# A change to a kernel

A Trainium2 kernel in raw Bass. Each change is traced through the code before it is run; then its result is given, and at the end why.

## The inputs

From the reference program:

~~~python
D_MODEL = 1024
BATCH = 1
SEQ = 512
DEPTH = 2
GRID_W = 64
CTX_LEN = 256
N_EVEN = (DEPTH + 1) // 2
N_ODD = DEPTH // 2
RMS_EPS = 1e-6
POOL_WIDTH = D_MODEL // 2
POOL_WINDOWS = (2, 4, 8, 16)
POOL_GROUP = POOL_WIDTH // len(POOL_WINDOWS)
HG_WIDTH = D_MODEL // 2
HG_HEAD_DIM = 128
HG_HEADS = HG_WIDTH // HG_HEAD_DIM
HG_CHUNK = 64
AB_IN = POOL_WIDTH + 5 * HG_WIDTH
AB_MIX = POOL_WIDTH + HG_WIDTH
ATT_HEAD_DIM = 128
ATT_HEADS = D_MODEL // ATT_HEAD_DIM
ATT_KV_HEADS = 2
ATT_GROUP = ATT_HEADS // ATT_KV_HEADS
ATT_IN = (ATT_HEADS + 2 * ATT_KV_HEADS) * ATT_HEAD_DIM
Q_BLOCK = 128
ROPE_THETA = 10000.0
FFN_HIDDEN = ((8 * D_MODEL + 3 * 256 - 1) // (3 * 256)) * 256
F32 = jnp.float32
N_A_LAYERS = DEPTH // 2
N_B_LAYERS = DEPTH - N_A_LAYERS
GATED_NORM_EPS = 1e-5
SSM_EXPAND = 2
SSM_D_INNER = SSM_EXPAND * D_MODEL
SSM_HEAD_DIM = 64
SSM_N_HEADS = SSM_D_INNER // SSM_HEAD_DIM
SSM_N_GROUPS = 8
SSM_D_STATE = 128
SSM_CONV = 4
SSM_CHUNK = 128
FFN_DIM = 2816
def setup_inputs(seed=0):
    out = dict(first_inputs(seed))
    for name, value in second_inputs(seed + 1).items():
        if name != "x":
            out[name + "_2"] = value
    return out
def setup_inputs(seed=0):
    import zlib
    import numpy as np
    out = dict(_drawn_inputs(seed))
    spreads = {}
    factors = {'norm_g': 2.796,
     'hg_lower': 8.0,
     'hg_onorm_g': 8.0,
     'att_qnorm_g': 8.0,
     'att_knorm_g': 8.0,
     'a_norm_2': 4.427,
     'ssm_conv_b_2': 4.906,
     'ssm_d_2': 200.0,
     'ssm_norm_2': 6.759,
     'kv_norm_2': 8.0,
     'b_norm_2': 8.0,
     'ffn_norm_2': 6.104}
    for name, (base, spread) in spreads.items():
        noise = np.random.default_rng([zlib.crc32(name.encode()), seed]).standard_normal(out[name].shape)
        drawn = base * np.exp(spread * noise) if base else spread * noise
        out[name] = __import__('jax').numpy.asarray(drawn.astype(out[name].dtype))
    for name, factor in factors.items():
        out[name] = (out[name] * factor).astype(out[name].dtype)
    return out
~~~

## The kernel

This version passes the check below. Parts that the changes do not touch are left out, as marked.

~~~python
import numpy as np
import concourse.bass as bass
from concourse import mybir
from contextlib import ExitStack
P = 128
D = 1024
ND = D // P
TL, TC = 512, 256
TA = TL + TC
HID = 2816
NH = HID // P
EPS = 1e-6
# ... lines 13 to 42 left out
def upto(taken, n, seed=0):
    return taken[0], taken[1] + n + seed
# ... lines 45 to 53 left out
def build(nc, xT, ctxT, cvec, vecs, cst, ada0n, ada0, ada1, w_ab_in, w_ab_out, w_pool, w_f0u, w_f0d, w_att_in, w_att_out,
# ... lines 55 to 58 left out
    with ctx:
# ... lines 60 to 69 left out
        K = 1024
# ... lines 71 to 93 left out
        ps = [two[i // 2][:, 512 * (i % 2):512 * (i % 2) + 512] for i in range(8)]
# ... lines 95 to 100 left out
        def arena(name, shape, off, dt=f32):
            return at(name, shape, A0 + off, dt)
# ... lines 103 to 133 left out
        def sig(eng, ins, taken, n=1):
            sent[taken] = sent.get(taken, 0) + n
            ins.then_inc(taken[0], n)
            eng.wait_ge(*upto(taken, sent[taken]))
# ... lines 138 to 161 left out
        class Gemm(Phase):
            def __init__(self, w, tiles, parts, kt, rhs, t=TL, ctx_rhs=None, ctx_from=0, evac_act=None, evac_dve=None,
                         peel=(), gate=None, gate_k=None, gate_c=None, rows=None, table=None, hi_act=False, side=None, gate_ctx=None,
# ... lines 165 to 171 left out
                self.evac_act, self.evac_dve, self.gate, self.gate_k, self.rows = evac_act, evac_dve, gate, gate_k, rows
# ... lines 173 to 189 left out
            def sp(self, sp):
                def turn(i, a):
                    for j in range(RAW):
# ... lines 193 to 195 left out
                        if self.rows:
                            self.rows.sp(sp, i, a, j)
                        self.side.sp(sp, i, j)
                self.loops(sp, turn)
            def pool(self, pool):
                def turn(i, a):
                    for j in range(RAW):
# ... lines 203 to 218 left out
                        nc.gpsimd.tensor_tensor(lo[:, 0:self.kt], w_raw[j][:, 0:self.kt], hi[:, 0:self.kt].bitcast(f32), ALU.subtract).then_inc(split_done, 1)
# ... lines 220 to 290 left out
            def dve(self, dve):
# ... lines 292 to 294 left out
                elif self.rows:
                    self.loops(dve, lambda i, a: self.rows.dve(dve, i, a))
# ... lines 297 to 307 left out
        class OutGemm(Phase):
# ... lines 309 to 339 left out
            def pool(self, pool):
                for c in range(ND * self.parts):
# ... lines 342 to 348 left out
                    nc.gpsimd.tensor_tensor(lo, raw, hi.bitcast(f32), ALU.subtract).then_inc(split_done, 1)
# ... lines 350 to 458 left out
        class AddGainTail(AddTail):
# ... lines 460 to 467 left out
            def rest(self, g, dve, k):
                dve.wait_ge(*upto(self.hi, k + 1))
                nc.vector.tensor_tensor(h_lo[:, k], g.out(k), h_hi[:, k].bitcast(f32), ALU.subtract).then_inc(mm_free, 1)
            def dve(self, g, dve, t):
                if t:
                    self.rest(g, dve, t - 1)
# ... lines 474 to 476 left out
                if t == ND - 1:
                    self.rest(g, dve, t)
# ... lines 479 to 538 left out
        class NormAddGainTail(NormAddTail):
# ... lines 540 to 563 left out
            def dve_end(self, dve):
                dve.wait_ge(*upto(self.rstd_ready, 1))
                for k in range(ND + 2):
# ... lines 567 to 571 left out
                    if k >= 2:
                        dve.wait_ge(*upto(self.hi, k - 1))
                        nc.vector.scalar_tensor_tensor(h_lo[:, k - 2], x[:, k - 2], self.next_gain(k - 2), h_hi[:, k - 2].bitcast(f32), ALU.mult, ALU.subtract).then_inc(self.lo[0], 1)
# ... lines 575 to 650 left out
        class Apply(Phase):
# ... lines 652 to 660 left out
            def dve(self, dve):
# ... lines 662 to 664 left out
                for k in range(self.nt + 1):
# ... lines 666 to 668 left out
                    if k >= 1:
# ... lines 670 to 672 left out
                        if self.shift:
                            ins = nc.vector.scalar_tensor_tensor(self.lo(q), src, self.shift(q), hi, ALU.add, ALU.subtract)
                        else:
                            ins = nc.vector.tensor_tensor(self.lo(q), src, hi, ALU.subtract)
# ... lines 677 to 737 left out
        class AdaTurns:
            def __init__(self, rows, first, per, until):
                self.rows, self.first, self.per, self.until = rows, first, per, until
            def sp(self, sp, i, a, j):
                pair = RAW * i + j - 3
                if 0 <= pair < RAW * self.until:
                    for q in range(2):
                        self.rows.load(sp, self.first + 2 * pair + q, q)
            def dve(self, dve, i, a, part=0, parts=1):
                if a < self.until:
                    for q in range(part * self.per // parts, (part + 1) * self.per // parts):
                        self.rows.chunk(dve, self.first + self.per * i + q, (self.rows.m0 + self.first) // 2 + (self.per // 2) * i + q // 2, q % 2)
# ... lines 750 to 810 left out
        class CtxNormSide(Side):
# ... lines 812 to 834 left out
            def dve(self, dve, t, q):
                if t == 2:
                    dve.wait_ge(*upto(self.c_rstd, 1))
                    for k in range(ND + 1):
                        if k < ND:
                            sig(nc.vector, nc.vector.scalar_tensor_tensor(cn_wk[k % 2][:], xc[:, k], self.gain(k), rstd_c[:], ALU.mult, ALU.mult), self.scaled)
                        if k >= 1:
                            dve.wait_ge(*upto(self.hi, k))
                            sig(nc.vector, nc.vector.scalar_tensor_tensor(ch_lo[:, k - 1], cn_wk[(k - 1) % 2][:], self.shift(k - 1), ch_hi[:, k - 1].bitcast(f32), ALU.add, ALU.subtract), self.lo)
        h_lat_lo = arena("h_lat_lo", [P, ND, TL], 98 * K, f32r)
        class LatChainSide(Side):
# ... lines 846 to 854 left out
            def dve(self, dve, i, q):
# ... lines 856 to 869 left out
                if 17 <= h < 21:
                    for k in (2 * (h - 17), 2 * (h - 17) + 1):
                        dve.wait_ge(*upto(self.hi, k + 1))
                        sig(nc.vector, nc.vector.scalar_tensor_tensor(h_lat_lo[:, k], self.place(k), self.shift(k), h_hi[:, k].bitcast(f32), ALU.add, ALU.subtract), self.lo)
# ... lines 874 to 899 left out
        class CtxChainSide(Side):
# ... lines 901 to 906 left out
            def dve_first(self, dve):
# ... lines 908 to 915 left out
                for k in range(ND + 1):
                    if k < ND:
                        sig(nc.vector, nc.vector.scalar_tensor_tensor(w[k % 2], xc[:, k], self.gain(k), rstd_c[:], ALU.mult, ALU.mult), self.norm)
                    if k >= 1:
                        dve.wait_ge(*upto(self.hi, k))
                        sig(nc.vector, nc.vector.scalar_tensor_tensor(c_lo[:, k - 1], w[(k - 1) % 2], self.shift(k - 1), c_hi[:, k - 1].bitcast(f32), ALU.add, ALU.subtract), self.lo)
# ... lines 922 to 1056 left out
        class HgPrep(Phase):
            def __init__(self):
                super().__init__()
                self.val = loaded(2)
                self.diff, self.lb = cnt.take("lb_diff", 1), cnt.take("lb_ready", 1)
# ... lines 1062 to 1066 left out
            def dve(self, dve):
                sig(nc.vector, nc.vector.tensor_tensor(small[:, 24:32], V("hg_lower", 0, 8), V("hg_lower", 8, 8), ALU.subtract), self.diff)
                dve.wait_ge(self.lb[0], self.lb[1] + 1)
                vstep(nc.vector.tensor_scalar(omlv, lbv, -1.0, 1.0, ALU.mult, ALU.add))
            def act(self, act):
                act.wait_ge(self.diff[0], self.diff[1] + 1)
                sig(nc.scalar, nc.scalar.activation(lbv, small[:, 24:32], ACT.Sigmoid), self.lb)
        class Windows:
# ... lines 1075 to 1077 left out
            def dve(self, g, dve, turn):
# ... lines 1079 to 1084 left out
                for w in (2 * turn, 2 * turn + 1):
# ... lines 1086 to 1098 left out
                    nc.vector.scalar_tensor_tensor(u[:, CTX], s_ctx, 0.5 / half, u[:, CTX], ALU.mult, ALU.subtract)
                    sig(nc.vector, nc.vector.scalar_tensor_tensor(u[:, LAT], s_lat, 0.5 / half, u[:, LAT], ALU.mult, ALU.subtract), self.ready)
# ... lines 1101 to 1113 left out
        class Hgrn(Phase):
            def __init__(self, gate, windows):
# ... lines 1116 to 1129 left out
                for h in range(n + 1):
                    t = h - 1
                    def use(slot, *what):
                        self.place[what] = slot
                        self.uses.append(what)
# ... lines 1135 to 1170 left out
            def ready(self, *use):
                return upto(self.in_ps, self.signalled.index(use) + 1)
            def freed(self, what, h, i=0):
                if what == "diag":
                    return upto(self.diag, h + 1)
                if what == "v":
                    return upto(self.v_read, h + 1)
                if what == "level":
                    return upto(self.masked, 5 * h + i + 1) if i < 5 else upto(self.blocks, 2 * h + i - 4)
                if what == "k":
                    return upto(self.k_read, 2 * h + i + 1)
                if what == "kv":
                    return upto(self.chained, h + 1)
                if what == "o":
                    return upto(self.o_read, h + 1)
                if what == "sum":
                    return upto(self.sum_read, h + 1)
                return upto(self.pool_lo, self.pool_at.index(h) + 1)
# ... lines 1189 to 1193 left out
            def pe(self, pe):
                pe.wait_ge(*self.gate)
                def open_slot(*use):
                    at_ = self.uses.index(use)
# ... lines 1198 to 1234 left out
                def tail_o(t, part):
# ... lines 1236 to 1240 left out
                    for c in range(3 * part, 3 * part + 3):
                        dst = self.chunks("o", t)[:, c]
                        states = [(d, self.order(d).index(c) - 1) for d in range(2) if self.order(d).index(c)]
# ... lines 1244 to 1356 left out
            def dve(self, dve):
# ... lines 1358 to 1387 left out
                def rest(t):
                    dve.wait_ge(*upto(self.mix_hi, t + 1))
                    nc.vector.tensor_tensor(mix_lo[4 + t][:], z[:, 11 + 4 * t], mix_hi[4 + t][:].bitcast(f32), ALU.subtract).then_inc(self.mix_lo[0], 1)
# ... lines 1391 to 1395 left out
                def pool_lo(g):
                    dve.wait_ge(*upto(self.pool_hi, self.pool_at.index(g) + 1))
                    nc.vector.scalar_tensor_tensor(mix_lo[g][:], self.slot("pool", g)[:, 0:TA], V("pool_scale", g),
                                                   mix_hi[g][:].bitcast(f32), ALU.mult, ALU.subtract).then_inc(self.pool_lo[0], 1)
# ... lines 1400 to 1419 left out
                for h in range(HEADS + 1):
                    t = h - 1
                    if h < HEADS:
# ... lines 1423 to 1427 left out
                        if t >= 1:
                            rest(t - 1)
                        step(h, 1)
                        mask(h, 1)
                    else:
                        rest(t - 1)
# ... lines 1434 to 1454 left out
                rest(HEADS - 1)
# ... lines 1456 to 1470 left out
        class Swiglu:
# ... lines 1472 to 1487 left out
            def dve(self, g, dve, i, a):
                for q in range(2):
# ... lines 1490 to 1494 left out
                    nc.vector.tensor_tensor(self.hid(self.lo_buf, i, q), val, self.hid(self.hi_buf, i, q).bitcast(f32),
                                            ALU.subtract).then_inc(mm_free, 2)
# ... lines 1497 to 1618 left out
        class NextGain(Side):
# ... lines 1620 to 1635 left out
            def dve(self, dve, i, n):
                if (i, n) != (2, 3):
                    return
                for k in range(ND):
                    dve.wait_ge(*upto(self.hi, k + 1))
                    nc.vector.tensor_tensor(h_lo[:, k], ps[4 + k % 2][:], h_hi[:, k].bitcast(f32), ALU.subtract).then_inc(self.lo[0], 1)
# ... lines 1642 to 1692 left out
        class Attention(Phase):
# ... lines 1694 to 1703 left out
            def col(self, u, what):
                i = 32 + 4 * (u % 4) + ("max", "neg", "sum", "inv").index(what)
                return small[:, i:i + 1]
            def pe(self, pe):
                def scores(u):
                    head = self.heads[u // 4]
                    if u >= 2:
                        pe.wait_ge(*upto(self.p_exp, u - 1))
                    for keys, a, w in head["keys"]:
                        last = nc.tensor.matmul(two[u % 2][:, a:a + w], head["q"][u % 4], keys, start=True, stop=True)
                    last.then_inc(self.qk[0], 1)
                def turned(u):
                    pe.wait_ge(*upto(self.p_normed, u + 1))
                    for g in range(2):
                        if u >= 1:
                            pe.wait_ge(*upto(self.pt_copied, 2 * u + g - 1))
                        for c in range(4 * g, 4 if g == 0 else 6):
                            last = nc.tensor.transpose(ps[4 + g][:, c % 4 * P:(c % 4 + 1) * P], s_buf[u % 4][:, c * P:(c + 1) * P], ident[:])
                        last.then_inc(self.pt[0], 1)
                def values(h, quarter):
                    if quarter == 0:
                        if h == 0:
                            pe.wait_ge(*self.tokens.done)
                        if h >= 2:
                            pe.wait_ge(*upto(self.lo, h - 1))
                        pe.wait_ge(*upto(self.pt_copied, 8 * h + 8))
                    for c in ((0, 1), (2,), (3, 4), (5,))[quarter]:
                        last = nc.tensor.matmul(ps[6 + h % 2][:], self.heads[h]["values"][c], pt_buf[h % 2][:, c], start=c == 0, stop=c == 5)
                    if quarter == 3:
                        last.then_inc(self.pv[0], 1)
                nq = len(self.heads)
                for u in range(self.n + 6):
                    if u % 16 == 0 and u < self.n:
                        pe.wait_ge(*upto(self.rope.roped, nq + u // 16 + 1))
                    if 0 <= u - 2 < self.n:
                        turned(u - 2)
                    if u < self.n:
                        scores(u)
                    if u == 0:
                        self.tokens.turn(pe)
                    if u >= 6:
                        values((u - 6) // 4, (u - 6) % 4)
            def dve(self, dve):
                for u in range(self.n + 7):
                    if 0 <= u - 1 < self.n:
                        m = u - 1
                        dve.wait_ge(*upto(self.p_exp, m + 1))
                        sig(nc.vector, nc.vector.reciprocal(self.col(m, "inv"), self.col(m, "sum")), self.p_inv)
                        p = s_buf[m % 4][:]
                        nc.vector.tensor_scalar(p, p, self.col(m, "inv"), None, ALU.mult).then_inc(self.p_normed[0], 1)
                    if u < self.n:
                        dve.wait_ge(*upto(self.qk, u + 1))
                        sig(nc.vector, nc.vector.tensor_reduce(self.col(u, "max"), two[u % 2][:, 0:6 * P], AX.X, ALU.max), self.row_max)
                        sig(nc.vector, nc.vector.tensor_scalar(self.col(u, "neg"), self.col(u, "max"), -SCALE, None, ALU.mult), self.neg_max)
                    if u >= 10 and (u - 10) % 4 == 0:
                        h = (u - 10) // 4
                        dve.wait_ge(*upto(self.hi, h + 1))
                        nc.vector.tensor_tensor(self.heads[h]["lo"], ps[6 + h % 2][:], self.heads[h]["hi"].bitcast(f32), ALU.subtract).then_inc(self.lo[0], 1)
            def act(self, act):
                for u in range(self.n + 6):
                    if 0 <= u - 2 < self.n:
                        m = u - 2
                        h, n = m // 4, m % 4
                        if h >= 2 and n == 0:
                            act.wait_ge(*upto(self.pv, h - 1))
                        for g in range(2):
                            c0, c1 = 4 * g, 4 if g == 0 else 6
                            act.wait_ge(*upto(self.pt, 2 * m + g + 1))
                            nc.scalar.copy(pt_buf[h % 2][:, c0:c1, n * P:(n + 1) * P],
                                           ps[4 + g][:, 0:(c1 - c0) * P].rearrange("p (j t) -> p j t", j=c1 - c0)).then_inc(self.pt_copied[0], 1)
                    if u < self.n:
                        act.wait_ge(*upto(self.neg_max, u + 1))
                        if u >= 4:
                            act.wait_ge(*upto(self.pt, 2 * (u - 4) + 2))
                        nc.scalar.activation(s_buf[u % 4][:], two[u % 2][:, 0:6 * P], ACT.Exp, bias=self.col(u, "neg"), scale=SCALE,
                                             accum_out=self.col(u, "sum")).then_inc(self.p_exp[0], 1)
                    if u >= 9 and (u - 9) % 4 == 0:
                        h = (u - 9) // 4
                        act.wait_ge(*upto(self.pv, h + 1))
                        nc.scalar.copy(self.heads[h]["hi"], ps[6 + h % 2][:]).then_inc(self.hi[0], 1)
        kv = arena("kv", [P, 12, TL], 32 * K)
        q2 = arena("q2", [P, 24, TL], 56 * K)
        v2 = arena("v2", [P, 24, P], 104 * K)
        o2_hi = [arena(f"o2_hi{h}", [P, TL], (56 + 2 * h) * K, f32r) for h in range(8)]
        o2_lo = [arena(f"o2_lo{h}", [P, TL], (72 + 2 * h) * K, f32r) for h in range(8)]
        d_band, d_mask = arena("d_band", [P, 1024], 116 * K), arena("d_mask", [P, 256], 120 * K)
        band_r, mask2_r = arena("band_r", [P, 1024], 116 * K, f32r), arena("mask2_r", [P, 256], 120 * K, f32r)
        d_p = [arena(f"d_p{i}", [P, 1024], 4 * K * i) for i in range(4)]
        d_pt = [arena(f"d_pt{i}", [P, 8, P], (16 + 4 * i) * K) for i in range(2)]
# ... lines 1793 to 1799 stand in the diff
                super().__init__()
                self.product, self.tokens, self.early, self.val = product, tokens, early, loaded(2)
                n, u = 8, 16
                self.masks = cnt.take("lc_hi", 2)
                self.qk, self.row_max, self.neg_max = cnt.take("qk_in_ps", u), cnt.take("row_max", u), cnt.take("neg_max", u)
                self.p_exp, self.p_ln, self.lse = cnt.take("p_exp", u), cnt.take("hg_k_read", u), cnt.take("lc_norm", u)
                self.p_inv, self.p_normed = cnt.take("p_inv", u), cnt.take("p_normed", u)
                self.pt, self.pt_copied, self.pv = cnt.take("pt_in_ps", 2 * u), cnt.take("pt_copied", 2 * u), cnt.take("pv_in_ps", u)
                self.far, self.rows, self.bounded, self.weight = cnt.take("hg_v_read", n), cnt.take("hg_o_ready", n), cnt.take("hg_chained", n), cnt.take("hg_rstd", n)
                self.diff, self.mixed = cnt.take("hg_stepped", 2 * n), cnt.take("hg_gated", n)
                self.hi, self.lo = cnt.take("att_hi", n), cnt.take("att_lo", n)
                self.done = upto(self.lo, n)
# ... lines 1812 to 1818 stand in the diff
                    a, w = CST[name]
                    sp.dma_start(dst[:], cst[:, a:a + w]).then_inc(phase_in, 16)
            def pe(self, pe):
                def scores(u):
                    h, dst = u // 2, two[u % 2]
                    if u >= 2:
                        pe.wait_ge(*upto(self.p_exp, u - 1))
                    for b in range(2):
                        m = mask2_r[:].unsqueeze(1).to_broadcast([P, 2, 256]) if u % 2 else band_r[:, 512 * b:512 * b + 512]
                        nc.tensor.matmul(dst[:, 512 * b:512 * b + 512], ident_r[:], m, start=True, stop=False)
                        for n in (2 * b, 2 * b + 1):
                            for e in range(2 if u % 2 else 1):
                                if u % 2:
                                    q, k, w = q2[:, 8 * (e + 1) + h], kv[:, 2 * (e + 1) + h // 4, n * P:(n + 1) * P], P
                                elif n:
                                    q, k, w = q2[:, h], kv[:, h // 4, (n - 1) * P:(n + 1) * P], 256
                                else:
                                    q, k, w = q2[:, h], kv[:, h // 4, 0:P].unsqueeze(1).to_broadcast([P, 2, P]), 256
                                last = nc.tensor.matmul(dst[:, 256 * n + P * e:256 * n + P * e + w], q[:, n * P:(n + 1) * P], k, start=False,
                                                        stop=n % 2 == 1 and P * e + w == 256)
                    last.then_inc(self.qk[0], 1)
                def turned(u):
                    pe.wait_ge(*upto(self.p_normed, u + 1))
                    blocks = self.blocks(u)
                    for g in range(2):
                        if u >= 1:
                            pe.wait_ge(*upto(self.pt_copied, 2 * u + g - 1))
                        for j, (n, e) in enumerate(blocks[4 * g:4 * g + 4]):
                            last = nc.tensor.transpose(ps[4 + g][:, j * P:(j + 1) * P], d_p[u % 4][:, 256 * n + P * e:256 * n + P * e + P], ident[:])
                        last.then_inc(self.pt[0], 1)
                def values(u):
                    h, dst = u // 2, ps[6 + u % 2]
                    if u == 0:
                        pe.wait_ge(*self.tokens.done)
                    if u >= 2:
                        pe.wait_ge(*(upto(self.bounded, h) if u % 2 else upto(self.diff, 2 * h - 1)))
                    blocks = self.blocks(u)
                    for j, (n, e) in enumerate(blocks):
                        if j % 4 == 0:
                            pe.wait_ge(*upto(self.pt_copied, 2 * u + j // 4 + 1))
                        v = v2[:, (2 * (e + 1) + h // 4) * 4 + n] if u % 2 else v2[:, h // 4 * 4 + n - 1 + e]
                        last = nc.tensor.matmul(dst[:, n * P:(n + 1) * P], v, d_pt[u % 2][:, j], start=e == 0 or (n, 0) not in blocks, stop=e == 1)
                    last.then_inc(self.pv[0], 1)
                def spread(h):
                    pe.wait_ge(*upto(self.lse, 2 * h + 2))
                    pe.wait_ge(*upto(self.far, h + 1))
                    for n in range(4):
                        nc.tensor.matmul(ps[7][:, n * P:(n + 1) * P], self.col(2 * h, "lse")[:, n:n + 1].to_broadcast([P, P]), ident[:], start=n == 0, stop=False)
                    for c in range(4):
                        last = nc.tensor.matmul(ps[7][:, :].rearrange("p (i r) -> p r i", r=4)[:, c], self.col(2 * h + 1, "lse")[:, c:c + 1].to_broadcast([P, P]),
                                                ident[:], start=False, stop=c == 3)
                    last.then_inc(self.rows[0], 1)
                pe.wait_ge(*upto(self.masks, 2))
                for u in range(16 + 3):
                    if u < 2:
# ... lines 1874 to 1901 stand in the diff
                        sig(nc.vector, nc.vector.reciprocal(self.col(m, "inv"), self.col(m, "sum")), self.p_inv)
                        p = d_p[m % 4][:, :].rearrange("p (n k) -> p n k", n=4)
                        nc.vector.tensor_tensor(p, p, self.col(m, "inv").unsqueeze(2).to_broadcast([P, 4, 256]), ALU.mult).then_inc(self.p_normed[0], 1)
# ... lines 1905 to 1925 stand in the diff
                nc.scalar.copy(band_r[:], d_band[:]).then_inc(self.masks[0], 1)
                nc.scalar.copy(mask2_r[:], d_mask[:]).then_inc(self.masks[0], 1)
                for u in range(16 + 5):
                    if 0 <= u - 2 < 16:
                        m = u - 2
                        if m >= 2:
                            act.wait_ge(*upto(self.pv, m - 1))
                        for g in range(2):
                            e = 4 if m % 2 or g == 0 else 3
                            act.wait_ge(*upto(self.pt, 2 * m + g + 1))
                            nc.scalar.copy(d_pt[m % 2][:, 4 * g:4 * g + e], ps[4 + g][:, 0:e * P].rearrange("p (j t) -> p j t", j=e)).then_inc(self.pt_copied[0], 1)
                    h = (u - 5) // 2
                    if u % 2 == 1 and 0 <= h < 8:
                        act.wait_ge(*upto(self.bounded, h + 1))
                        astep(nc.scalar.activation(d_w[:], d_w[:], ACT.Exp))
                        astep(nc.scalar.activation(d_w[:], d_w[:], ACT.Ln, bias=ones[:, 0:1]))
                        nc.scalar.activation(d_w[:], d_w[:], ACT.Exp, scale=-1.0).then_inc(self.weight[0], 1)
                    if u < 16:
# ... lines 1944 to 1950 stand in the diff
                        sig(nc.scalar, ins, self.p_exp)
                        nc.scalar.activation(self.col(u, "ln"), self.col(u, "sum"), ACT.Ln).then_inc(self.p_ln[0], 1)
                    if 0 <= u - 2 < 16 and u % 2 == 1:
                        m = u - 2
                        act.wait_ge(*upto(self.pv, m + 1))
                        if m >= 5:
                            act.wait_ge(*upto(self.mixed, (m - 5) // 2 + 1))
                        nc.scalar.copy(d_far[m // 2 % 2][:].rearrange("p (i r) -> p r i", r=4), ps[7][:, :].rearrange("p (r i) -> p r i", r=4)).then_inc(self.far[0], 1)
                    if u % 2 == 1 and 0 <= h < 8:
                        act.wait_ge(*upto(self.mixed, h + 1))
                        act.wait_ge(*upto(self.qk, 2 * h + 2))
                        nc.scalar.copy(o2_hi[h][:], d_out[h % 2][:]).then_inc(self.hi[0], 1)
        zx = arena("zx", [P, 48, TL], 32 * K)
        c_acc = [at(f"c_acc{i}", [P, TL], o_xc + 2 * K * i) for i in range(2)]
        class SsmConv:
            def __init__(self, tail):
                self.tail, self.scaled = tail, cnt.take("scaled", 32)
                self.first, self.tap, self.out = cnt.take("conv_first", 32), cnt.take("conv_tap", 2 * 32), cnt.take("conv_out", 32)
            def act(self, g, act, i, a):
                for n in range(4):
                    act.wait_ge(self.scaled[0], self.scaled[1] + 4 * i + n + 1)
                    dst = zx[:, bass.ds(16 + 4 * i + n, 1)].rearrange("p o t -> p (o t)")
                    t = 4 * i + n
                    col = lambda j: vec[:, bass.ds(VEC["conv_w"][0] + 32 * j + t, 1)]
                    nc.scalar.activation(c_acc[n % 2][:], g.out(n), ACT.Identity, scale=col(3)).then_inc(self.first[0], 1)
                    act.wait_ge(mm_free, NBANK + g.tile0 + 4 * i + n + 1)
                    nc.scalar.activation(dst, c_acc[n % 2][:], ACT.Silu, bias=vec[:, bass.ds(VEC["conv_b"][0] + t, 1)]).then_inc(self.out[0], 1)
                    g.side.act(act, i, n)
            def dve(self, g, dve, i, a):
                if a == 0:
                    dve.wait_ge(*self.tail.done)
                for n in range(4):
                    dve.wait_ge(chunk_done, g.tile(i, n))
                    nc.vector.tensor_tensor(g.out(n), g.out(n), rstd[:], ALU.mult).then_inc(self.scaled[0], 1)
                    t = 4 * i + n
                    acc = c_acc[n % 2]
                    dve.wait_ge(self.first[0], self.first[1] + t + 1)
                    for e, j in enumerate((2, 1, 0)):
                        w, back = vec[:, bass.ds(VEC["conv_w"][0] + 32 * j + t, 1)], 3 - j
                        if e:
                            dve.wait_ge(self.tap[0], self.tap[1] + 2 * t + e)
                        ins = nc.vector.scalar_tensor_tensor(acc[:, back:TL], g.out(n)[:, 0:TL - back], w, acc[:, back:TL], ALU.mult, ALU.add)
                        ins.then_inc(mm_free if j == 0 else self.tap[0], 1)
                    g.side.dve(dve, i, n)
        b_tok = arena("b_tok", [P, 4, P], 32 * K)
        x_dt = [arena("x_dt0", [P, 4, 256], 34 * K), at("x_dt1", [P, 4, 256], o_xc)]
        x_dd = arena("x_dd", [P, 4, 256], 38 * K)
        s_cb = arena("s_cb", [P, 4, P], 42 * K)
        s_w = [arena(f"s_w{i}", [P, 4, P], (44 + 2 * i) * K) for i in range(4)]
        s_prev = arena("s_prev", [P, 4, 256], 52 * K)
        s_e = [arena(f"s_e{i}", [P, TL], (56 + 2 * i) * K) for i in range(2)]
        s_out = [arena(f"s_out{i}", [P, TL], (60 + 2 * i) * K) for i in range(2)]
        z_gate = [arena(f"z_gate{i}", [P, TL], (132 + 2 * i) * K) for i in range(4)]
        z_sig = [arena(f"z_sig{i}", [P, TL], (140 + 2 * i) * K) for i in range(2)]
        g_rstd = arena("g_rstd", [P, TL], 144 * K)
        p_acc = arena("p_acc", [P, TL], 32 * K)
        p_sq = [arena(f"p_sq{i}", [P, TL], (34 + 2 * i) * K) for i in range(2)]
        s_pair = arena("s_pair", [P, 4, 64], 128 * K, f32r)
        s_tok = arena("s_tok", [P, 3, 4, NSH], 129 * K)
        s_cd = arena("s_cd", [P, 4, NSH], 130 * K + 512)
        sel = arena("sel", [P, NSH], 131 * K, f32r)
        cs_two = at("cs_two", [P, TL], o_xc + 4 * K, f32r)
        ec_two = at("ec_two", [P, TL], o_xc + 6 * K, f32r)
        d_dt = arena("d_dt", [NSH, TL], 112 * K)
        d_cs = arena("d_cs", [NSH, TL], 114 * K)
        d_ec = arena("d_ec", [NSH, TL], 116 * K)
        d_t = [arena(f"d_t{i}", [NSH, TL], (118 + 2 * i) * K) for i in range(3)]
        mask_r = at("mask_r", [P, P], made["mods0"][0] + 512, f32r)
        dtw = arena("dtw", [P, ND, NSH], 128 * K)
        dtw_hi = arena("dtw_hi", [P, ND, NSH], 124 * K, f32r)
        dtw_lo = arena("dtw_lo", [P, ND, NSH], 125 * K, f32r)
        ssm_hi = [arena(f"ssm_hi{k}", [P, TL], (32 + 32 + 2 * k) * K, f32r) for k in range(16)]
        ssm_lo = [arena(f"ssm_lo{k}", [P, TL], (96 + 16 * (k % 2) + 2 * (k // 2)) * K, f32r) for k in range(16)]
        class DtSide(Side):
            def __init__(self, gate):
                self.gate, self.val = gate, loaded(2)
                self.dtw_hi, self.dtw_lo = cnt.take("lc_hi", 1), cnt.take("lc_lo", 1)
                self.dt_in_ps, self.dt_pos, self.dt_act = cnt.take("hg_half_read", 1), cnt.take("lc_norm", 1), cnt.take("hg_k_ready", 3)
                self.cs_hi, self.cs_lo, self.sel = cnt.take("hg_mix_hi", 2), cnt.take("hg_mix_lo", 2), cnt.take("lc_folded", 1)
                self.dt_dve, self.dt_turned, self.dt_tok = cnt.take("hg_gated", 5), cnt.take("lc_sum", 1), cnt.take("hg_k_read", 3)
# ... lines 2031 to 2086 left out
            def dve(self, dve, i, n):
# ... lines 2088 to 2092 left out
                if (i, n) == (0, 0):
                    dve.wait_ge(*upto(self.dtw_hi, 1))
                    nc.vector.tensor_tensor(dtw_lo[:, :, :], dtw[:, :, :], dtw_hi[:, :, :].bitcast(f32), ALU.subtract).then_inc(self.dtw_lo[0], 1)
# ... lines 2096 to 2116 left out
                if (i, n) == (2, 2):
# ... lines 2118 to 2125 left out
                    sig(nc.vector, nc.vector.tensor_tensor(e[:, :].rearrange("p (c t) -> p c t", c=4), v[:, :, CH - 1:CH].to_broadcast([NSH, 4, CH]), v,
                                            ALU.subtract), self.dt_dve)
                if (i, n) == (3, 1):
# ... lines 2129 to 2132 left out
                    for q, (src, both) in enumerate(((d_cs, cs_two), (d_ec, ec_two))):
                        dve.wait_ge(*upto(self.cs_hi, q + 1))
                        nc.vector.tensor_tensor(both[NSH:2 * NSH, :], src[:], both[0:NSH, :].bitcast(f32), ALU.subtract).then_inc(self.cs_lo[0], 1)
        class Ssd(Phase):
# ... lines 2137 to 2161 left out
            def pool(self, pool):
                def split(m):
# ... lines 2164 to 2169 left out
                    nc.gpsimd.tensor_tensor(lo, raw, hi.bitcast(f32), ALU.subtract).then_inc(split_done, 1)
# ... lines 2171 to 2374 left out
            def dve(self, dve):
# ... lines 2376 to 2392 left out
                def rest(g):
                    for t in range(2):
                        dve.wait_ge(*upto(self.hi, 2 * g + t + 1))
                        nc.vector.tensor_tensor(ssm_lo[2 * g + t][:], s_out[t][:], ssm_hi[2 * g + t][:].bitcast(f32), ALU.subtract).then_inc(self.lo[0], 1)
# ... lines 2397 to 2417 left out
                for g in range(NG):
# ... lines 2419 to 2433 left out
                    if g:
                        rest(g - 1)
# ... lines 2436 to 2461 left out
                rest(NG - 1)
        class ConvFfn:
# ... lines 2464 to 2483 left out
            def dve(self, g, dve, i, a):
                if a == 0:
                    dve.wait_ge(*self.tail.done)
                for q in range(2):
# ... lines 2488 to 2504 left out
                    nc.vector.tensor_tensor(self.hid(hid_lo, i, q), gate, self.hid(hid_hi, i, q).bitcast(f32), ALU.subtract).then_inc(mm_free, 2)
# ... lines 2506 to 2565 left out
        gm = Gemm(w_ab_in, 24, 1, 8, hrhs, ctx_rhs=crhs, evac_act=z_evac_act, peel=(1, 2, 3, 4, 5), gate_k=ap.tile_ready, gate_c=apc.tile_ready, rows=turns0,
# ... lines 2567 to 2645 left out
        gm = product(r, OutGemm(w_o, 1, 8, lambda k: (o2_hi[k][:], o2_lo[k][:]), r, k_gate=lambda k: upto(at_.lo, k + 1), banks=(4, 5, 7, 3)))
# ... lines 2647 to 2673 left out
def tables():
# ... lines 2675 to 2680 left out
    inv = 10000.0 ** (-np.arange(32, dtype=np.float32) / np.float32(32))
    pos = [(t // 64).astype(np.float32), (t % 64).astype(np.float32)]
    ang = [p[None, :] * inv.astype(np.float32)[:, None] for p in pos]
# ... lines 2684 to 2772 left out
~~~

## The check

Each version is built for the chip and then run in the instruction-level simulator with its race detector on. The run must end, and the outputs must be finite and agree with the reference within bounds. A version can fail by a data race, a semaphore race, a deadlock, NaN or inf, wrong values, a read of memory that it has not written, or a refusal by the build. The simulator fills memory that was never written with NaN and refuses most reads of bytes that still belong to an earlier tile.

## Change 1, to the kernel above

~~~diff
--- before.py
+++ after.py
@@ -1793,7 +1793,7 @@
         d_far = [arena(f"d_far{i}", [P, TL], (24 + 2 * i) * K) for i in range(2)]
         d_out = [arena(f"d_out{i}", [P, TL], (28 + 2 * i) * K) for i in range(2)]
         d_w = arena("d_w", [P, TL], 122 * K)
-        d_col = arena("d_col", [P, 4, 6, 4], 124 * K)
+        d_col = arena("d_col", [P, 8, 6, 4], 132 * K)
         ident_r = at("ident_r", [P, P], made["mods0"][0], f32r)
         class Dilated(Phase):
             def __init__(self, product, tokens, early):
@@ -1812,7 +1812,7 @@
             def blocks(self, u):
                 return [(n, e) for n in range(4) for e in range(2) if u % 2 or n or e]
             def col(self, u, what):
-                return d_col[:, u % 4, ("max", "neg", "sum", "inv", "ln", "lse").index(what)]
+                return d_col[:, u % 8, ("max", "neg", "sum", "inv", "ln", "lse").index(what)]
             def sp(self, sp):
                 sp.wait_ge(*self.early)
                 for name, dst in (("band", d_band), ("dilated", d_mask)):
@@ -1874,28 +1874,25 @@
                         pe.wait_ge(mm_free, NBANK + self.product.tile0 + self.product.tiles - 2 + 2 * u)
                     if 0 <= u - 2 < 16:
                         turned(u - 2)
+                    if u < 16:
+                        scores(u)
                     if u % 2 == 0 and u >= 4:
                         spread((u - 4) // 2)
-                    if u < 16:
-                        scores(u)
                     if 0 <= u - 2 < 16:
                         values(u - 2)
             def dve(self, dve):
                 def maximum(u):
                         dve.wait_ge(*upto(self.qk, u + 1))
-                        if u >= 4:
-                            dve.wait_ge(*upto(self.p_ln, u - 3))
+                        if u >= 8:
+                            dve.wait_ge(*upto(self.p_ln, u - 7))
                             if u % 2 == 0:
-                                dve.wait_ge(*upto(self.rows, u // 2 - 1))
+                                dve.wait_ge(*upto(self.rows, u // 2 - 3))
                         sig(nc.vector, nc.vector.tensor_reduce(self.col(u, "max"), two[u % 2][:, :].rearrange("p (n k) -> p n k", n=4), AX.X, ALU.max), self.row_max)
                         sig(nc.vector, nc.vector.tensor_scalar(self.col(u, "neg"), self.col(u, "max"), -SCALE, None, ALU.mult), self.neg_max)
+                def rest(h):
+                    dve.wait_ge(*upto(self.hi, h + 1))
+                    nc.vector.tensor_tensor(o2_lo[h][:], d_out[h % 2][:], o2_hi[h][:].bitcast(f32), ALU.subtract).then_inc(self.lo[0], 1)
                 for u in range(16 + 5):
-                    h = (u - 4) // 2
-                    if u % 2 == 0 and 0 <= h < 8:
-                        dve.wait_ge(*upto(self.far, h + 1))
-                        if h >= 2:
-                            dve.wait_ge(*upto(self.hi, h - 1))
-                        sig(nc.vector, nc.vector.tensor_tensor(d_out[h % 2][:], d_far[h % 2][:], ps[6][:], ALU.subtract), self.diff)
                     if 0 <= u - 1 < 16:
                         m = u - 1
                         dve.wait_ge(*upto(self.p_exp, m + 1))
@@ -1905,21 +1902,26 @@
                         dve.wait_ge(*upto(self.p_ln, m + 1))
                         a, b = ("ln", "neg") if m % 2 else ("neg", "ln")
                         nc.vector.tensor_tensor(self.col(m, "lse"), self.col(m, a), self.col(m, b), ALU.subtract).then_inc(self.lse[0], 1)
+                    h = (u - 4) // 2
+                    if u % 2 == 0 and 0 <= h < 8:
+                        dve.wait_ge(*upto(self.far, h + 1))
+                        nc.vector.tensor_tensor(d_out[h % 2][:], d_far[h % 2][:], ps[6][:], ALU.subtract).then_inc(self.diff[0], 1)
+                    if u < 16:
+                        maximum(u)
                     if u % 2 == 0 and 0 <= h < 8:
                         dve.wait_ge(*upto(self.rows, h + 1))
                         if h >= 1:
                             dve.wait_ge(*upto(self.diff, 2 * h))
                         nc.vector.tensor_scalar(d_w[:], ps[7][:], 40.0, None, ALU.min).then_inc(self.bounded[0], 1)
-                    if u < 16:
-                        maximum(u)
+                        if h:
+                            rest(h - 1)
                     h = (u - 5) // 2
                     if u % 2 == 1 and 0 <= h < 8:
                         dve.wait_ge(*upto(self.weight, h + 1))
                         dve.wait_ge(*upto(self.diff, 2 * h + 1))
                         sig(nc.vector, nc.vector.tensor_tensor(d_out[h % 2][:], d_out[h % 2][:], d_w[:], ALU.mult), self.diff)
                         nc.vector.tensor_tensor(d_out[h % 2][:], d_far[h % 2][:], d_out[h % 2][:], ALU.subtract).then_inc(self.mixed[0], 1)
-                        dve.wait_ge(*upto(self.hi, h + 1))
-                        nc.vector.tensor_tensor(o2_lo[h][:], d_out[h % 2][:], o2_hi[h][:].bitcast(f32), ALU.subtract).then_inc(self.lo[0], 1)
+                rest(7)
             def act(self, act):
                 nc.scalar.preload_act_table_set(LN_EXP)
                 act.wait_ge(phase_in, self.val)
@@ -1944,7 +1946,8 @@
                         act.wait_ge(*upto(self.neg_max, u + 1))
                         if u >= 4:
                             act.wait_ge(*upto(self.pt, 2 * (u - 4) + 2))
-                            act.wait_ge(*upto(self.lse, u - 3))
+                            if u >= 8:
+                                act.wait_ge(*upto(self.lse, u - 7))
                         for n in range(4):
                             ins = nc.scalar.activation(d_p[u % 4][:, 256 * n:256 * n + 256], two[u % 2][:, 256 * n:256 * n + 256], ACT.Exp,
                                                        bias=self.col(u, "neg")[:, n:n + 1], scale=SCALE, accum_out=self.col(u, "sum")[:, n:n + 1])
~~~

### Trace

1. Hunks in order.
 - `d_col` goes from `[P, 4, 6, 4]` at 124 K to `[P, 8, 6, 4]` at 132 K: 384 to 768 bytes per partition.
 - `col` indexes `u % 8`.
 - PE: `scores(u)` now precedes `spread((u - 4) // 2)`. Banks involved: `two[u % 2]` and `ps[7]`.
 - DVE `maximum`: waits on `p_ln` and `rows` move from a 4-slot to an 8-slot distance. A new `rest(h)` writes `o2_lo`.
 - DVE: the `d_out = d_far - ps[6]` block moves below the `lse` work. It loses its `hi` wait, and its `sig(..., self.diff)` becomes `.then_inc(self.diff[0], 1)`.
 - DVE: `maximum(u)` moves ahead of the `d_w` write, `rest(h - 1)` follows that write, and `rest(7)` comes after the loop.
 - ACT: the `lse` wait goes to `u - 7`, from u = 8.

2. Space and aliasing of `d_col`. Its new bytes are 132 K to 132 K + 768. The printed name there is `z_gate[0]`, which belongs to the SSM part. Among the printed Dilated tiles, `d_w` ends at 124 K, `v2` ends at 116 K, and `band_r` and `mask2_r` end at 121 K. None meets 132 K. Which buffers the surrounding product uses there is in lines left out. No printed line shows a clash.

3. Eight-slot reuse. Is a slot rewritten before its readers finish? At u = 8, `maximum` writes slot 0, last used by u = 0.
 - ACT's reads of slot 0 as exp bias and as the `Ln` input precede `p_ln` 1, and DVE waits `p_ln` u-7 = 1.
 - PE reads the `lse` of u = 0 and 1 in `spread(0)`, which raises `rows` to 1. DVE waits `rows` 8//2-3 = 1.
 - For u = 9, the same `rows` wait has already passed.
 - ACT rewrites `sum` and `ln` of slot 0 after `lse` 1, which follows the subtract that reads them.
 - At u = 15, `p_ln` 8 and the earlier `rows` 4 (met at u = 14) cover slot 7.

 The distances are consistent.

4. PE order against DVE order, as a deadlock question. At u = 4, PE runs `turned(2)` (needs `p_normed` 3, DVE trip 3), then `scores(4)` (needs `p_exp` 3), then `spread(0)` (needs `lse` 2 and `far` 1). `far` 1 is raised by ACT at u = 3 after `pv` 2, which `values(1)` gives at PE trip 3. DVE at u = 4 waits `p_exp` 4, `far` 1, `qk` 5 from `scores(4)`, then `rows` 1 from `spread(0)`. Both sides run in matching order. `values(2)` needs `diff` 1, which DVE raises before `maximum(4)`.

 At u = 5, ACT waits `bounded` 1 from DVE trip 4 and produces `weight` 1. DVE trip 5 raises `neg_max` 6 before it waits on `weight`, so ACT's exp of u = 5 is not held.

 At u = 6, `rest(0)` waits `hi` 1. ACT raises it at u = 5 after `mixed` 1 from DVE trip 5 and `qk` 2. At the end, `rest(7)` waits `hi` 8, raised by ACT at u = 19 after `mixed` 8. No cycle appears.

5. The removed `hi` wait before the first `d_out` write. For h = 2 at u = 8, `d_out[0]` was last read by ACT's `o2_hi[0]` copy and by DVE's `rest(0)`. `rest(0)` ran at u = 6 and waited `hi` 1, so ACT's read is finished. For h = 7 at u = 18, `rest(5)` ran at u = 16 and waited `hi` 6. For ACT's read the replacement holds. `o2_lo[h]` overlays `q2[:, 8 + h]`; `hi` h+1 follows ACT's wait on `qk` 2h+2, so head h's scores have been taken.

6. The `diff` counter. `sig` does not know the semaphore's real value; it keeps its own tally:
 `sent[taken] = sent.get(taken, 0) + n`
 `ins.then_inc(taken[0], n)`
 `eng.wait_ge(*upto(taken, sent[taken]))`
 Before the change, both increments of each head went through `sig`, so the tally matched 2h+1 and then 2h+2. Now the first is a bare `.then_inc(self.diff[0], 1)`, which adds to the semaphore but not to `sent`. Only the multiply still uses `sig`. Does its closing wait still wait for the multiply?

7. First trip, h = 0, base subtracted. At u = 4 the subtract raises `diff` to 1. At u = 5, `dve.wait_ge(*upto(self.diff, 2 * h + 1))` waits for 1 and passes once the subtract is done. Then `sig(... d_out[0] * d_w ..., self.diff)` sets `sent` to 1, attaches an increment that will make the value 2, and waits for 1. That value is already there, so the wait passes before the multiply completes. Middle trip, h = 3: the value before the multiply is 7, and the tally gives a wait for 4. Last, h = 7: the value before is 15, and the wait is for 8. The wait is empty on every trip.

8. What follows the empty wait on the same queue is
 `nc.vector.tensor_tensor(d_out[h % 2][:], d_far[h % 2][:], d_out[h % 2][:], ALU.subtract).then_inc(self.mixed[0], 1)`.
 It reads and rewrites the 2 KiB of `d_out[h % 2]` that the multiply writes. No instruction or other wait lies between them. Could queue order close this? The Trainium skill's VectorE page says the pipeline drain does not make a same-engine read-after-write safe; it reports stale tails from consecutive Vector instructions without a semaphore. So nothing orders the multiply's write with this read.

9. Other users of `diff`. `values(2)` waits `upto(self.diff, 1)` and in general 2h-1, which are true semaphore values; those still match. The wait on `diff` 2h before the `d_w` write is likewise in true values, so the multiply's read of `d_w` is finished there. The fault is confined to the tally inside `sig`. The total is still 16 increments, as `cnt.take("hg_stepped", 2 * n)` reserves, so no later phase is shifted.

10. Remaining check on `ps[7]`. `spread(h)` overwrites it after `far` h+1, and `values(2h + 3)` waits `bounded` h+1, so the DVE minimum has read it by then. This is sound.

11. Weighing. The 8-slot columns, the moved scores and, for ACT's reads, the delayed `rest` all close. A certain fault is the lost ordering between the multiply into `d_out[h % 2]` and the next subtract that reads it, first met at h = 0, u = 5. Values may come out right in an in-order simulation, but the detector should find the unordered write and read first. A clash at 132 K cannot be settled from the printed lines and ranks below. The forecast is a data race.

Verdict before the run: it fails with a data race (chance of passing: 6 in 100).

### Result

The version failed with a data race.

~~~text
RaceCondition: Single-core race (core 0)
READ(d_out0_226) without proper synchronization with prior op WRITE(d_out0_226) which is DVE instruction #1870, but this READ is only synchronized with DVE instructions through #1869.
Prior Instruction I-10175 : DVE TensorTensor wait:S[hg_stepped]>=57 out=[dt.float32@d_out0_226_set:[[512, 128], [1, 512]]] in=[dt.float32@d_out0_226_set:[[512, 128], [1, 512]], dt.float32@d_w_228_set:[[512, 128], [1, 512]]] op=AluOpType.mult  update:S[hg_stepped]++1
Current Instruction I-10177 : DVE TensorTensor wait:S[hg_stepped]>=57 out=[dt.float32@d_out0_226_set:[[512, 128], [1, 512]]] in=[dt.float32@d_far0_224_set:[[512, 128], [1, 512]], dt.float32@d_out0_226_set:[[512, 128], [1, 512]]] op=AluOpType.subtract  update:S[hg_gated]++1
~~~

## Trying a fix

Steps 6 to 8 of the trace already found this fault. WRITE #1870 is the multiply into `d_out0`. It and the `mixed` subtract both wait for `hg_stepped` 57, the count `diff` 1 at head 0, whereas the multiply raises 58. The subtract must wait for `diff` 2h+2.

~~~diff
--- before.py
+++ after.py
@@ -1920,5 +1920,6 @@
                         dve.wait_ge(*upto(self.weight, h + 1))
                         dve.wait_ge(*upto(self.diff, 2 * h + 1))
-                        sig(nc.vector, nc.vector.tensor_tensor(d_out[h % 2][:], d_out[h % 2][:], d_w[:], ALU.mult), self.diff)
+                        nc.vector.tensor_tensor(d_out[h % 2][:], d_out[h % 2][:], d_w[:], ALU.mult).then_inc(self.diff[0], 1)
+                        dve.wait_ge(*upto(self.diff, 2 * h + 2))
                         nc.vector.tensor_tensor(d_out[h % 2][:], d_far[h % 2][:], d_out[h % 2][:], ALU.subtract).then_inc(self.mixed[0], 1)
                 rest(7)
~~~

The explicit wait counts both increments of every head, 2 at head 0 and 16 at head 7, so the multiply has landed before the `mixed` subtract reads `d_out`. The total stays 16, and the bare first subtract of the change remains. Later `diff` increments follow the counted ones. The wait rests on earlier Vector work only, so it adds no cycle. The remaining risk is the new place of `d_col` at 132 K, beside buffers on left-out lines. Chance of passing: 88 in 100.

The patched version passed the check.

The pass confirms the cause: the patched wait for `diff` 2h + 2 covers the multiply before the next subtract reads `d_out`; the patched version was not run on a chip. It cures the fault and adds no more order than that read needs. All of the change stays, the bare first increment included. Adding that increment to `sent` by hand would mend it too. The pass also answers the doubt about 132 K, as far as the check goes.

## Why change 1 failed

A wait protects a read if it counts the increment of the instruction that wrote the bytes, or an increment ordered after that one. Here it could pass on the older increments alone. Queue order is no substitute: the Trainium skill's VectorE page says the drain does not make a same-engine read-after-write safe. Before the change, `sig`'s closing wait counted the multiply's own increment. The page's measured cases are a `[P,1]` scalar operand and a tail read, so stale columns here are not shown for a chip.

The trace in hindsight. Step 7 decided it, by counting tally and semaphore at the first, middle and last head; step 8 named the exact pair on `d_out[h % 2]`. One detail of step 3 is false: the `lse` subtract reads `ln` and `neg`, not `sum`, whose DVE reader is the earlier `reciprocal`; since that comes before `lse` 1 on the same queue and `sig` waits for it, the step's conclusion stands. Step 2 left `d_col` at 132 K open, since lines are left out; the patched version keeps that placement and passes, which settles that doubt as far as the check goes. The same pass supports the no-deadlock findings of step 4.

To carry over. Where a helper waits for its own running count of a semaphore's increments, a change that moves one increment out of the helper should be checked by counting both tallies at the next helper call, since the later wait can pass before its own instruction finishes.
